# A change to a kernel

A Trainium2 kernel in raw Bass. Each change is traced through the code before it is run; then its result is given, and at the end why.

## The inputs

From the reference program:

~~~python
D_MODEL = 1024
BATCH = 1
SEQ = 256
DEPTH = 2
GRID_W = 64
CTX_LEN = 256
MIX_HALF = D_MODEL // 2
RET_HEADS = 4
RET_DV = MIX_HALF // RET_HEADS
RET_DK = RET_DV // 2
RET_DECAY_BASE = 5
GLA_HEADS = 4
GLA_DV = MIX_HALF // GLA_HEADS
GLA_DK = GLA_DV // 2
GLA_GATE_RANK = 16
GLA_GATE_TAU = 16.0
SCAN_CHUNK = 64
RET_QK = RET_HEADS * RET_DK
RET_V = RET_HEADS * RET_DV
GLA_QK = GLA_HEADS * GLA_DK
GLA_V = GLA_HEADS * GLA_DV
EVEN_SPLITS = (RET_QK, RET_QK, RET_V, RET_V, GLA_QK, GLA_QK, GLA_V, GLA_V, 2 * GLA_GATE_RANK)
EVEN_PROJ = 2 * RET_QK + 2 * RET_V + 2 * GLA_QK + 2 * GLA_V + 2 * GLA_GATE_RANK
ATT_HEAD_DIM = 64
ATT_Q_HEADS = D_MODEL // ATT_HEAD_DIM
ATT_GROUP = 4
ATT_KV_HEADS = ATT_Q_HEADS // ATT_GROUP
WINDOW = 128
ATT_BLOCK = 128
ATT_QW = ATT_Q_HEADS * ATT_HEAD_DIM
ATT_KVW = ATT_KV_HEADS * ATT_HEAD_DIM
ATT_PROJ = ATT_QW + 2 * ATT_KVW
ROPE_BASE = 10000.0
D_FF = 4 * D_MODEL
DEEPNORM_ALPHA = (2.0 * DEPTH) ** 0.25
LN_EPS = 1e-5
RMS_EPS = 1e-6
def setup_inputs(seed=0):
    out = dict(first_inputs(seed))
    for name, value in second_inputs(seed + 1).items():
        if name != "x":
            out[name + "_2"] = value
    return out
def setup_inputs(seed=0):
    import zlib
    import numpy as np
    out = dict(_drawn_inputs(seed))
    spreads = {}
    factors = {'ev_gla_gk_b': 8.0,
     'ev_gla_norm_g': 8.0,
     'od_sink': 8.0,
     'norm1_g_2': 4.004,
     'norm2_g_2': 7.382,
     'lb_logits_2': 7.178,
     'rec_out_g_2': 8.0,
     'q_norm_g_2': 8.0,
     'k_norm_g_2': 8.0,
     'idx_k_norm_g_2': 6.263,
     'idx_k_norm_b_2': 7.14,
     'attn_out_g_2': 8.0,
     'b_rg_2': 8.0,
     'b_re_2': 28.753}
    for name, (base, spread) in spreads.items():
        noise = np.random.default_rng([zlib.crc32(name.encode()), seed]).standard_normal(out[name].shape)
        drawn = base * np.exp(spread * noise) if base else spread * noise
        out[name] = __import__('jax').numpy.asarray(drawn.astype(out[name].dtype))
    for name, factor in factors.items():
        out[name] = (out[name] * factor).astype(out[name].dtype)
    return out
~~~

## The kernel

This version passes the check below. Parts that the changes do not touch are left out, as marked.

~~~python
from contextlib import ExitStack
import numpy as np
import concourse.bass as bass
from concourse import mybir
ALU = mybir.AluOpType
ACT = mybir.ActivationFunctionType
AX = mybir.AxisListType
F32 = mybir.dt.float32
I32 = mybir.dt.int32
P = 128
D = 1024
KC = D // P
T = 256
NT = 4
X0 = 2
DFF = 4 * D
ALPHA = 4.0 ** 0.25
LN_EPS = 1e-5
RMS_EPS = 1e-6
RING = 4
# ... lines 21 to 35 left out
    at = 0
# ... lines 37 to 107 left out
EV_TAKES = {(1, 0): (0, 4), (1, 2): (0, 5), (2, 0): (0, 6), (4, 1): (0, 7), (4, 3): (0, 8), (5, 1): (0, 9),
            (6, 0): (0, 10), (6, 2): (0, 11)}
# ... lines 110 to 115 stand in the diff
    return (i + 3) % RING
def moe_order():
    order = []
    for e in range(NEXP):
        order.append(e)
# ... lines 121 to 127 stand in the diff
def weight_stream():
    def part(name, lo, hi):
        return [(name, c) for c in range(lo, hi)]
    def with_mods(name, n):
        s = []
        for c in range(n):
# ... lines 134 to 140 stand in the diff
    STREAM = weight_stream()
    load_no = {key: n for n, key in enumerate(STREAM)}
# ... lines 143 to 149 left out
    with ExitStack() as ctx:
        def sb(name, shape, dt=F32):
            return ctx.enter_context(nc.sbuf_tensor(name, shape, dt))
        def sem(name):
            return ctx.enter_context(nc.semaphore(name))
        psum = ctx.enter_context(nc.psum_tensor("psum", [P, BANKS, 512], F32))
        wring = sb("wring", [P, RING, KC, 512])
        xres = sb("xres", [P, NT, D])
        wide = sb("wide", [P, KC * 512 + 22 * 256])
        big = sb("big", [P, 16384])
        gate = sb("gate", [P, 2, D])
        lnb = sb("lnb", [P, 2, D])
        const = sb("const", [P, CONST_W])
        cols = sb("cols", [P, 192])
# ... lines 164 to 171 left out
        tmp = wide[:, KC * 512:]
# ... lines 173 to 176 left out
        def region(base, at, *shape):
            n = int(np.prod(shape))
            v = base[:, at:at + n]
            if len(shape) == 1:
                return v
            names = "abcd"[:len(shape)]
            return v.rearrange(f"p ({' '.join(names)}) -> p {' '.join(names)}",
                               **{names[i]: shape[i] for i in range(1, len(shape))})
        CARRY = {(0, 1): 0, (0, 2): 1, (0, 3): 2, (1, 0): 3, (1, 3): 4, (1, 2): 5}
        qkT = region(big, 0, 8, 512)
        vtok = region(big, 4096, NT, D)
        gtok = region(big, 8192, NT, D)
# ... lines 189 to 195 stand in the diff
        exp_gla = region(tmp, 1024, 2, 4, P)
        amask = (region(tmp, 0, 8, P), region(gate[:, :, :].rearrange("p a b -> p (a b)"), 0, 8, P))
        sqb = region(tmp, 1024, 8, P)
# ... lines 199 to 219 left out
        q_raw = region(big, 0, 8, T)
        k_raw = region(big, 2048, 2, T)
        qT = region(big, 2560, 8, T)
        kT = region(big, 4608, 2, 512)
        v1 = region(big, 5632, NT, T)
# ... lines 225 to 293 left out
        ubuf = region(tmp, 5120, 512)
# ... lines 295 to 306 left out
        xn = region(tmp, 0, 2, D)
# ... lines 308 to 325 left out
        place = region(lnb_flat, 1152, 2, NEXP)
# ... lines 327 to 362 left out
        w_landed = [sem(f"w_landed{s}") for s in range(RING)]
        w_used = sem("w_used")
        bank_full = sem("bank_full")
# ... lines 366 to 375 left out
        relu_ready = sem("relu_ready")
# ... lines 377 to 406 left out
        mod_summed = sem("mod_summed")
        sq_ready = sem("sq_ready")
        x_ready = sem("x_ready")
# ... lines 410 to 422 left out
        xn_ready = sem("xn_ready")
# ... lines 424 to 454 left out
        he_ready = sem("he_ready")
# ... lines 456 to 461 stand in the diff
        pick_turned = sem("pick_turned")
# ... lines 463 to 469 left out
        slot_free = {}
        def att_bank(n):
            return psum[:, ATT_BANKS[n], :]
        def att_pair(j):
            return psum[:, ATT_BANKS[2 * j]:ATT_BANKS[2 * j] + 2, :]
# ... lines 475 to 482 stand in the diff
            return bank_freed[bank_no[name] % BANKS]
        def moved(name):
            return freed(name), bank_no[name] // BANKS + 1
        def bank_of(name, n):
            return bank(name).rearrange("p (a n) -> p a n", a=n)
        PARTS = {"mlp0c": (0, 1, 1, 0, 2, 2), "mlp0x": (0, 1, 0, T, 2, 2), "mix1c": (1, 0, 1, 0, 2, 3), "mix1x": (1, 0, 0, T, 2, 3),
# ... lines 489 to 498 left out
        LEADS = {"0c": (0, T, 2), "0x": (T, 2 * T, 2), "1a": (0, P, 4), "1b": (P, 2 * P, 4)}
# ... lines 500 to 511 stand in the diff
            def weights(key):
                i = load_no[key]
                pe.wait_ge(w_landed[slot_of(i)], 16 * (i // RING + 1))
                return wring[:, slot_of(i), :, :]
            def mm(o, a, b, first=True, last=True):
                return nc.tensor.matmul(o, a, b, start=first, stop=last)
# ... lines 518 to 540 left out
            def sum_rows(chunk):
                if chunk is None:
                    return
# ... lines 544 to 550 stand in the diff
                for v in range(vectors(l)):
# ... lines 552 to 561 left out
            def gate_rows(l, half):
                pe.wait_ge(modc_ready, l + 2)
                for c in range(2):
                    for v in ((0, 1) if l == 0 else (1,)):
                        o = claim(f"gate{l}{half}{c}{v}")
                        for j in range(4):
                            col = modc[:, l, 24 * half + 16 + 4 * c + j, 1 - v:2 - v]
# ... lines 569 to 578 stand in the diff
                for b in range(KC // per):
                    o = claim(f"xT{stage}{b}")
                    for j in range(per):
                        k = b * per + j
                        for t in range(n):
                            last = turn(o[:, (j * n + t) * P:(j * n + t + 1) * P], src[:, tiles[t], k * P:(k + 1) * P])
                    last.then_inc(bank_full, 1)
            def wait_h(stage):
                for b in banks_of(stage):
                    pe.wait_ge(*moved(f"xT{stage}{b}"))
# ... lines 589 to 596 left out
            def tokens(name, w, t, width=512, at=0, chunk=None):
                sum_rows(chunk)
                o = claim(name)
                for k in range(KC):
                    last = mm(o[:, 0:width], hT[:, k, t * P:(t + 1) * P], w[:, k, at:at + width], k == 0, k == KC - 1)
                last.then_inc(bank_full, 1)
# ... lines 603 to 625 left out
            def lead(part):
                lo, hi, per = LEADS[part]
# ... lines 628 to 636 left out
            def up_project(l, n):
                release((f"up{l}", 0))
                for c in range(1, 8):
                    w = weights((f"up{l}", c))
# ... lines 641 to 688 stand in the diff
            turn(o[:, 0:96], rows1[0:96, :])
# ... lines 690 to 813 left out
            pe.wait_ge(x_ready, 2)
# ... lines 815 to 818 left out
            pe.wait_ge(x_ready, 4)
            turn_x("mlp0x", xres, (2, 3))
            gate_rows(0, 1)
# ... lines 822 to 852 stand in the diff
                for j in range(2):
                    for k in range(KC):
                        for e in range(2):
                            at = 256 * e + (2 * b + j) * HD
# ... lines 857 to 861 left out
            def rotate(name, src, of):
                for n in of:
# ... lines 864 to 870 stand in the diff
            queries(1, 0)
# ... lines 872 to 878 stand in the diff
            def logits1(s, j):
# ... lines 880 to 934 left out
            def turn_first():
                pe.wait_ge(x_ready, 9)
# ... lines 937 to 940 left out
            pe.wait_ge(x_ready, 10)
            turn_x("mlp1b", xres, (3,))
            gate_rows(1, 1)
# ... lines 944 to 955 stand in the diff
                if t == 1:
                    release(("w_in", c))
# ... lines 958 to 969 left out
            pe.wait_ge(xn_ready, 2)
# ... lines 971 to 995 left out
            def by_heads(name, i, qs, ks):
                for m in range(2):
                    outs = [claim(f"{name}{i}{2 * m + j}") for j in range(2)]
# ... lines 999 to 1209 left out
        def _(sp):
            sp.dma_start(const[:, :], I["const_main"]).then_inc(consts_in, 16)
            for rows, at, src in ((rows1, 40, I["b_mod"][0:1]), (rows1, 88, I["lb_logits_2"]),
                                  (rows2, 0, I["b_mod"][1:2]), (rows2, 48, I["b_ada_2"][0:1])):
                n = src.shape[0] * src.shape[1] // P
                sp.dma_start(rows[at:at + n, :], rows_of(src)).then_inc(rows_in, 16)
            def source(key):
# ... lines 1217 to 1223 left out
                    return m[:, c * 512:(c + 1) * 512]
# ... lines 1225 to 1231 stand in the diff
                    c = EV_ORDER[c]
# ... lines 1233 to 1239 stand in the diff
            def by_halves(w):
                return w.rearrange("p (h c) n -> p h c n", h=2)
# ... lines 1242 to 1248 stand in the diff
                    for k in range(0, KC, 4):
                        sp.dma_start(w13_ring[e % 2][:, w, k:k + 4],
                                     src[0, e].rearrange("(p k) n -> p k n", p=P)[:, k:k + 4]).then_inc(w13_in[e % 2], 16)
            def load_down(e):
                if e < 2:
                    sp.wait_ge(bank_full, full("yT211"))
                else:
                    sp.wait_ge(down_done, AT[e - 2] + 1)
                sp.dma_start(by_halves(w2_ring[:, e % 2]), I["w2_2"][0, e].rearrange("(h p c) n -> p h c n", h=2, c=2)).then_inc(w2_in[e % 2], 16)
            def spill_expert(n):
                if n == 0:
                    sp.wait_ge(table_ready, 1)
                    sp.wait_ge(x_spread, 64)
                    sp.wait_ge(xs_turned, 1)
                return (sp.value_load(table_i[0:1, n:n + 1], min_val=0, max_val=NEXP - 1),
                        sp.value_load(table_i[0:1, SPILLS + n:SPILLS + n + 1], min_val=0, max_val=1))
            def load_spill_up(n):
                e, needed = spill_expert(n)
                if n > 0:
                    sp.wait_ge(up_done, AT[NEXP + n - 1] + 1)
# ... lines 1269 to 1273 left out
            def load_spill_down(n):
                e, needed = spill_expert(n)
                if n > 0:
                    sp.wait_ge(down_done, AT[NEXP + n - 1] + 1)
# ... lines 1278 to 1297 left out
            def step(ins):
                steps[0] += 1
                ins.then_inc(pool_step, 1)
                pool.wait_ge(pool_step, steps[0])
# ... lines 1302 to 1422 left out
        def _(act):
            steps = [0]
            def step(ins):
                steps[0] += 1
                ins.then_inc(act_step, 1)
                act.wait_ge(act_step, steps[0])
            counts = {}
            def signal(ins, s):
                counts[s.name] = counts.get(s.name, 0) + 1
                ins.then_inc(s, 1)
                act.wait_ge(s, counts[s.name])
            def free(ins, name):
                ins.then_inc(freed(name), 1)
                act.wait_ge(*moved(name))
            def f(o, a, func, **kw):
                return nc.scalar.activation(o, a, func, **kw)
# ... lines 1439 to 1441 left out
            act.dma_start(xres[:, 0:2, :], I["ctx"][0].rearrange("(t p) d -> p t d", p=P)).then_inc(x_in, 16)
            act.dma_start(xres[:, 2:4, :], I["x"][0].rearrange("(t p) d -> p t d", p=P)).then_inc(x_in, 16)
            act.wait_ge(bank_full, full("cols"))
            free(f(cols[:, :], bank("cols")[:, 0:192], ACT.Copy), "cols")
            act.wait_ge(*moved("cols"))
# ... lines 1447 to 1457 left out
            def modulate(part):
                l, half, v, at, n, done = PARTS[part]
                act.wait_ge(modc_ready, done)
                if (l, half) == (2, 1):
                    act.wait_ge(modp_in, 16)
                width, per = n * P, 4 // n
                for b in banks_of(part)[0::2]:
                    name = f"xT{part}{b}"
                    act.wait_ge(bank_full, full(name))
                    for j in range(per):
                        k = b * per + j
                        last = f(hT[:, k, at:at + width], bank(name)[:, j * width:(j + 1) * width], ACT.Identity,
                                 bias=shift_of(part, k), scale=scale_of(part, k))
                    free(last, name)
            def move(name, dst, src=None, func=ACT.Copy, **kw):
                act.wait_ge(bank_full, full(name))
                free(f(dst, bank(name) if src is None else src, func, **kw), name)
            def turned(l, t, n):
                dst = (yT, yT1, yT2)[l]
# ... lines 1477 to 1480 left out
            def gates(l, half):
                for c in range(2):
                    for v in ((0, 1) if l == 0 else (1,)):
                        move(f"gate{l}{half}{c}{v}", gate[:, v, c * 512:(c + 1) * 512])
            def relu_lead(part):
                lo, hi, per = LEADS[part]
# ... lines 1487 to 1497 stand in the diff
                move(f"modrow{c}", modrow[:, c, :])
# ... lines 1499 to 1572 left out
            modulate("mlp0x")
# ... lines 1574 to 1587 stand in the diff
                f(eT1[:, s % 2, j, e, :], att_bank(4 + e), ACT.Copy).then_inc(eT_by_act, 1)
# ... lines 1589 to 1598 left out
            def keep_rates(s):
# ... lines 1600 to 1602 left out
                f(rates1[:, s % 2, :], att_bank(7)[:, 0:T], ACT.Copy).then_inc(rates_kept, 1)
# ... lines 1604 to 1621 left out
            modulate("mlp1b")
# ... lines 1623 to 1628 stand in the diff
                for b in range(4):
# ... lines 1630 to 1730 left out
        def _(dve):
            steps = [0]
            v_ = nc.vector
            def step(ins):
                steps[0] += 1
                ins.then_inc(dve_step, 1)
                dve.wait_ge(dve_step, steps[0])
            counts = {}
            def signal(ins, s):
                counts[s.name] = counts.get(s.name, 0) + 1
                ins.then_inc(s, 1)
                dve.wait_ge(s, counts[s.name])
            def free(ins, name):
                ins.then_inc(freed(name), 1)
                dve.wait_ge(*moved(name))
# ... lines 1746 to 1749 left out
            def ready(name):
                dve.wait_ge(bank_full, full(name))
                return bank(name)
            def move(name, dst, src=None):
                ready(name)
                free(v_.tensor_copy(dst, bank(name) if src is None else src), name)
            def sum_mods(name, c, j):
                for l, m in BESIDE[name][c][j:j + 1]:
# ... lines 1758 to 1763 left out
                    for k in range(KC):
                        for v in range(V):
# ... lines 1766 to 1770 left out
                            else:
                                dve.wait_ge(dve_step, steps[0] - (V - 1))
                                ins = v_.scalar_tensor_tensor(acc, w, by, acc, ALU.mult, ALU.add)
# ... lines 1774 to 1780 left out
            def add_row(chunk):
# ... lines 1782 to 1790 left out
                else:
                    ins = v_.tensor_tensor(rows, rows, src, ALU.add)
                free(ins, name)
                dve.sem_inc(rows_added, 1)
            def finish_mod(l, c0, c1):
# ... lines 1796 to 1805 left out
                for half in ((1,) if c0 == 4 else (0, 1)):
# ... lines 1807 to 1810 left out
                    if l == 2:
                        step(ins)
                        gain = cols[:, 24 + 8 * half:32 + 8 * half].unsqueeze(2)
                        ins = v_.tensor_tensor(scales, scales, gain, ALU.mult)
                signal(ins, modc_ready)
            def finish_first(half):
                for c in (half, 2 + half):
# ... lines 1818 to 1820 left out
                    dst = modc[:, 0, 4 * c:4 * c + 4, 0:2]
# ... lines 1822 to 1833 left out
            def modulate(part):
                l, half, v, at, n, done = PARTS[part]
                if (l, half) == (2, 1):
                    dve.wait_ge(modp_in, 16)
                width, per = n * P, 4 // n
                for b in banks_of(part)[1::2]:
                    name = f"xT{part}{b}"
                    ready(name)
                    for j in range(per):
                        k = b * per + j
                        last = v_.tensor_scalar(hT[:, k, at:at + width], bank(name)[:, j * width:(j + 1) * width],
                                                scale_of(part, k), shift_of(part, k), ALU.mult, ALU.add)
                    free(last, name)
            def residual(l, prefix, half_no, tiles, alpha=ALPHA):
                cs = slice(half_no * 512, (half_no + 1) * 512)
                for t in tiles:
                    name = f"{prefix}{half_no}{t}"
# ... lines 1851 to 1871 stand in the diff
                    x = xres[:, t, :]
# ... lines 1873 to 1881 left out
                    dve.wait_ge(x_ready, tiles_done[0])
# ... lines 1883 to 1887 left out
            def rms_row(t, dealt=False):
# ... lines 1889 to 1892 left out
                dst = xn[:, t, :]
                if dealt:
                    dst, x = dst.rearrange("p (k q) -> p k q", k=KC), x.rearrange("p (q k) -> p k q", k=KC)
                signal(v_.tensor_scalar(dst, x, lnr, None, ALU.mult), xn_ready)
            relus_seen = [0]
            def square(name, h, src):
                relus_seen[0] += 1
                dve.wait_ge(relu_ready, relus_seen[0])
                free(v_.tensor_tensor(h, h, src, ALU.mult), name)
            def square_lead(part):
# ... lines 1903 to 1918 stand in the diff
            for b in range(1, KC, 2):
                move(f"xTmix0{b}", hT[:, b, :])
# ... lines 1921 to 1949 left out
            def added(dr, t, slot):
                name = f"kv{t}{dr}"
                dst = carried[:, slot, :] if slot is not None else passing
# ... lines 1953 to 2063 left out
            square_lead("0c")
            sum_mods("up0", 0, 0)
# ... lines 2066 to 2079 stand in the diff
            for name in ("rotk", "rot00", "rot01", "rot10", "rot11"):
                b = int(name[3:], 2) if name != "rotk" else None
                src, dst = (k_raw, kT[:, :, T:2 * T]) if b is None else (q_raw[:, 2 * b:2 * b + 2, :], qT[:, 2 * b:2 * b + 2, :])
# ... lines 2083 to 2085 left out
                for n in ("k1x",) if b is None else (f"q1{b // 2}{b % 2}",):
                    dve.wait_ge(*moved(n))
# ... lines 2088 to 2093 stand in the diff
                gp, i, x = ATT_STEPS[s]
                return a.rearrange("p (g e a) -> p g e a", g=2, e=2)[:, gp, :, 2 * x + j]
# ... lines 2096 to 2142 left out
            sum_mods("up1", 0, 0)
            square_lead("1a")
# ... lines 2145 to 2155 stand in the diff
            for t in range(2):
                name = f"t28{t}"
# ... lines 2158 to 2186 left out
            def top_keys(i, rounds):
                for r in rounds:
# ... lines 2189 to 2193 left out
                    left = work[:, i, 0:KEYS[i]]
# ... lines 2195 to 2218 left out
            def level_diff(n):
# ... lines 2220 to 2222 left out
                if n < len(LEVELS):
                    L = LEVELS[n]
# ... lines 2225 to 2485 left out
~~~

## The check

Each version is built for the chip and then run in the instruction-level simulator with its race detector on. The run must end, and the outputs must be finite and agree with the reference within bounds. A version can fail by a data race, a semaphore race, a deadlock, NaN or inf, wrong values, a read of memory that it has not written, or a refusal by the build. The simulator fills memory that was never written with NaN and refuses most reads of bytes that still belong to an earlier tile.

## Change 1, to the kernel above

~~~diff
--- before.py
+++ after.py
@@ -110,6 +110,11 @@
 def due(name, c, f):
     group = BESIDE[name][c - 1] if c > 0 else []
     return group[f // 2] if f in (0, 2) and f // 2 < len(group) else None
+DOWN_PAIRS = {0: ((2, 3), (0, 1)), 1: ((2, 3),)}
+DOWN_STEPS = 8
+FIRST_STEP = {0: 0, 1: 2 * DOWN_STEPS}
+HELD = 4
+PRODUCTS = ("11", "12", "s4", "s1", "s2", "s3", "22")
 def vectors(l):
     return 2 if l < 2 else 1
 def slot_of(i):
@@ -121,7 +126,7 @@
         if e % 2 == 1 and e // 2 < SPILLS:
             order.append(NEXP + e // 2)
     return order
-ATT_BANKS = (0, 1, 6, 7, 2, 3, 4, 5)
+ATT_BANKS = (4, 5, 6, 7, 0, 1, 2, 3)
 ATT_STEPS = [(gp, i, x) for gp in range(2) for i in range(2) for x in range(2)]
 MOD_FIRST = (0, 2, 1, 3)
 W_IN_ORDER = (8, 7, 1, 0, 4, 5, 6, 2, 3)
@@ -134,7 +139,7 @@
             s += [(name, c)] + [(f"mod{l}", m) for l, m in BESIDE[name][c]]
         return s
     return ([("mod0", c) for c in MOD_FIRST] + with_mods("ev_in", 7) + part("out0", 0, 2)
-            + with_mods("up0", 8) + part("down0", 0, 8) + [("od_qkv", c) for c in (2, 0, 1)]
+            + with_mods("up0", 8) + part("down0", 0, 16) + [("od_qkv", c) for c in (2, 0, 1)]
             + part("out1", 0, 2) + with_mods("up1", 8) + part("down1", 0, 8)
             + [("w_in", c) for c in W_IN_ORDER] + part("out2", 0, 2))
 def build(nc, I, out):
@@ -189,7 +194,13 @@
         qd = region(big, 12288, 8, 512)
         kd = qkT
         yT = region(big, 0, KC, 512)
-        h1T = region(big, 0, 32, 512)
+        h1s = (region(big, 0, 32, 512), region(big, 0, 32, T))
+        wt1 = (region(wide, 0, 2, 512), region(big, 8192, 2, 512))
+        wt2 = (region(wide, 1024, 2, 512), region(big, 9216, 2, 512))
+        wt4 = ([region(tmp, 512, 2, 512)], [region(big, 10240 + 1024 * a, 2, 512) for a in range(HELD)])
+        asum = region(tmp, 2048, 2, 3, 2, P)
+        p11, q_sum, e_sum = (region(tmp, 3584 + 512 * a, 512) for a in range(3))
+        ps1 = (region(tmp, 0, 512), region(big, 14336, 512))
         rows1 = region(big, 0, P)
         rows2 = region(big, P, P)
         exp_ret = region(tmp, 0, 2, 4, P)
@@ -456,6 +467,12 @@
         he_turned = sem("he_turned")
         heT_ready = sem("heT_ready")
         down_done = sem("down_done")
+        asum_ready = sem("asum_ready")
+        wt_ready = sem("wt_ready")
+        wt1_used = sem("wt1_used")
+        wt2_used = sem("wt2_used")
+        wt4_used = sem("wt4_used")
+        product_full = sem("product_full")
         ysb_ready = sem("ysb_ready")
         y_stored = [sem(f"y_stored{a}") for a in range(3)]
         pick_ready = sem("pick_ready")
@@ -475,8 +492,31 @@
         ROWS_DMAS = 9
         L2_DMAS = 8
         bank_no = {}
+        full_no = {}
         def full(name):
-            return bank_no[name] + 1
+            return full_no[name] + 1
+        def step_no(l, p, s):
+            return FIRST_STEP[l] + DOWN_STEPS * p + s
+        def step_place(n):
+            l = 1 if n >= FIRST_STEP[1] else 0
+            return l, (n - FIRST_STEP[l]) // DOWN_STEPS, (n - FIRST_STEP[l]) % DOWN_STEPS
+        def product_of(name, n):
+            return product_full, len(PRODUCTS) * (n // DOWN_STEPS) + PRODUCTS.index(name) + 1
+        def used(name, n):
+            if n % DOWN_STEPS == DOWN_STEPS - 1:
+                return product_of(name, n)
+            sem_of = {"s1": wt1_used, "s2": wt2_used, "22": wt4_used}[name]
+            return sem_of, (DOWN_STEPS - 1) * (n // DOWN_STEPS) + n % DOWN_STEPS + 1
+        def tile_columns(l, t):
+            return slice((t - (X0 if l else 0)) * P, (t - (X0 if l else 0) + 1) * P)
+        def hidden(l, s, half):
+            at = 8 * (s // 2) + 2 * (s % 2) + 4 * half
+            return slice(at, at + 2)
+        def rows_of_half(s, half):
+            at = 2 * (s % 2) + 4 * half
+            return slice(at, at + 2)
+        def down_key(l, p, s, cols):
+            return f"down{l}", 8 * p + 2 * (s // 2) + cols
         def bank(name):
             return psum[:, bank_no[name] % BANKS, :]
         def freed(name):
@@ -500,12 +540,15 @@
         block = ctx.enter_context(nc.Block())
         @block.tensor
         def _(pe):
-            count, uses = [0], [0]
-            def claim(name):
+            count, fulls = [0], [0]
+            def claim(name, summed=False):
                 i = count[0]
                 count[0] += 1
                 assert name not in bank_no
                 bank_no[name] = i
+                if not summed:
+                    full_no[name] = fulls[0]
+                    fulls[0] += 1
                 if i >= BANKS:
                     pe.wait_ge(bank_freed[i % BANKS], i // BANKS)
                 return psum[:, i % BANKS, :]
@@ -544,7 +587,7 @@
                 l, m = chunk
                 n = SUMMED.index(chunk)
                 done = sum(vectors(x) for x, _ in SUMMED[:n + 1])
-                slot_free[load_no[(f"mod{l}", m)]] = (mod_summed, done)
+                slot_free[load_no[(f"mod{l}", m)]] = [(mod_summed, done)]
                 pe.wait_ge(mod_summed, done)
                 o = claim(f"mod{l}_{m}")
                 at = CONST_COLS["row"][0] + 31 - m
@@ -569,10 +612,7 @@
                             last = mm(o[:, j * P:(j + 1) * P], col.to_broadcast([P, P]), ident)
                         last.then_inc(bank_full, 1)
             def release(key):
-                slot_free[load_no[key]] = (bank_full, count[0])
-            def release_on_use(key):
-                uses[0] += 1
-                slot_free[load_no[key]] = (w_used, uses[0])
+                slot_free[load_no[key]] = [(bank_full, fulls[0])]
             def turn_x(stage, src, tiles):
                 n = len(tiles)
                 per = 4 // n
@@ -641,48 +681,53 @@
                     for f in range(4):
                         features(f"up{l}{4 * c + f}", w, f, 0, n, due(f"up{l}", c, f))
                     release((f"up{l}", c))
-            def down_products(l, half, o, t, i, g):
-                w = weights((f"down{l}", 4 * half + g))
-                for c in range(KC):
-                    last = mm(o, h1T[:, g * KC + c, i * P:(i + 1) * P], w[:, c, :], g == 0 and c == 0, g == 3 and c == KC - 1)
-                if g == 3:
-                    last.then_inc(bank_full, 1)
-                return last
-            def down_first(l, tiles):
-                pe.wait_ge(*moved(f"up{l}31"))
+            def down_step(l, p, s, outs, names):
+                n = step_no(l, p, s)
+                a, b = (tile_columns(l, t) for t in DOWN_PAIRS[l][p])
+                w0, w1 = (wring[:, slot_of(load_no[down_key(l, p, s, c)]), :, :] for c in range(2))
+                h, sums = h1s[l], asum[:, n % 2]
+                for name in names:
+                    if s == 0:
+                        outs[name] = claim(f"down{l}{p}{name}", True)
+                    if name == "11":
+                        if s % 2 == 0:
+                            weights(down_key(l, p, s, 0))
+                        left, right = h[:, hidden(l, s, 0), a], w0[:, rows_of_half(s, 0), :]
+                    elif name == "12":
+                        left, right = h[:, hidden(l, s, 1), a], w0[:, rows_of_half(s, 1), :]
+                    elif name == "s4":
+                        if s % 2 == 0:
+                            weights(down_key(l, p, s, 1))
+                        pe.wait_ge(asum_ready, n + 1)
+                        left, right = sums[:, 2], w1[:, rows_of_half(s, 1), :]
+                    elif name == "s1":
+                        pe.wait_ge(wt_ready, 4 * n + 1)
+                        left, right = sums[:, 0], wt1[l]
+                    elif name == "s2":
+                        pe.wait_ge(wt_ready, 4 * n + 3)
+                        left, right = sums[:, 1], wt2[l]
+                    elif name == "s3":
+                        pe.wait_ge(wt_ready, 4 * n + 2)
+                        left, right = h[:, hidden(l, s, 0), b], w1[:, rows_of_half(s, 0), :]
+                    else:
+                        pe.wait_ge(wt_ready, 4 * n + 4)
+                        left, right = h[:, hidden(l, s, 1), b], wt4[l][s % len(wt4[l])]
+                    for j in range(2):
+                        last = mm(outs[name], left[:, j, :], right[:, j, :], s == 0 and j == 0, s == DOWN_STEPS - 1 and j == 1)
+                    if s == DOWN_STEPS - 1:
+                        last.then_inc(product_full, 1)
+                    elif name == "s1":
+                        last.then_inc(wt1_used, 1)
+                    elif name == "s2":
+                        last.then_inc(wt2_used, 1)
+                    elif name == "22":
+                        last.then_inc(wt4_used, 1)
+                if s % 2 == 1:
+                    slot_free[load_no[down_key(l, p, s, 0)]] = [used("s2", n), (wt_ready, 4 * n + 4)]
+                    slot_free[load_no[down_key(l, p, s, 1)]] = [used("22", n)]
+            def down_begin(l):
+                pe.wait_ge(*moved(f"up{l}5"))
                 turn_rows(l + 1)
-                outs = [claim(f"down{l}0{t}") for t in tiles]
-                for g in range(4):
-                    for i, t in enumerate(tiles):
-                        last = down_products(l, 0, outs[i], t, i, g)
-                    if g < 3:
-                        last.then_inc(w_used, 1)
-                        release_on_use((f"down{l}", g))
-                release((f"down{l}", 3))
-            def last_products(h):
-                o = claim(f"down113{h}")
-                for g in range(4):
-                    w = weights(("down1", 4 + g))
-                    for c in range(KC):
-                        last = mm(o[:, 0:T], h1T[:, g * KC + c, P:2 * P], w[:, c, h * T:(h + 1) * T],
-                                  g == 0 and c == 0, g == 3 and c == KC - 1)
-                    if h == 1 and g < 3:
-                        last.then_inc(w_used, 1)
-                        release_on_use(("down1", 4 + g))
-                last.then_inc(bank_full, 1)
-                if h == 1:
-                    release(("down1", 7))
-            def down_second(l, tiles, i):
-                t = tiles[i]
-                o = claim(f"down{l}1{t}")
-                for g in range(4):
-                    last = down_products(l, 1, o, t, i, g)
-                    if i == len(tiles) - 1:
-                        if g < 3:
-                            last.then_inc(w_used, 1)
-                            release_on_use((f"down{l}", 4 + g))
-                        else:
-                            release((f"down{l}", 4 + g))
             pe.wait_ge(consts_in, 16)
             pe.wait_ge(rows_in, ROWS_DMAS * 16)
             o = claim("cols")
@@ -822,31 +867,24 @@
             wait_h("mlp0x")
             lead("0x")
             up_project(0, 2 * T)
-            down_first(0, range(NT))
-            for t in range(NT - 1):
-                down_second(0, range(NT), t)
+            down_begin(0)
+            for p in range(2):
+                outs = {}
+                for s in range(DOWN_STEPS - p):
+                    down_step(0, p, s, outs, PRODUCTS)
+            down_step(0, 1, DOWN_STEPS - 1, outs, PRODUCTS[0:5])
             pe.wait_ge(x_ready, 6)
-            turn_x("mix1c", xres, (0, 1))
-            down_second(0, range(NT), NT - 1)
-            wait_h("mix1c")
-            w = weights(("od_qkv", 2))
+            turn_x("mix1x", xres, (2, 3))
+            down_step(0, 1, DOWN_STEPS - 1, outs, PRODUCTS[5:])
             def keys1(name, lo):
+                w = weights(("od_qkv", 2))
                 o = claim(name)
                 for p in range(2):
                     for k in range(KC):
                         last = mm(o[:, p * T:(p + 1) * T], w[:, k, p * P:(p + 1) * P], hT[:, k, lo:lo + T], k == 0, k == KC - 1)
                 last.then_inc(bank_full, 1)
-            keys1("k1c", 0)
-            for t in range(2):
-                tokens(f"v1{t}", w, t, T, T)
-            pe.wait_ge(x_ready, 8)
-            turn_x("mix1x", xres, (2, 3))
-            gate_rows(1, 0)
-            wait_h("mix1x")
-            keys1("k1x", T)
-            for t in range(2, NT):
-                tokens(f"v1{t}", w, t, T, T)
-            release(("od_qkv", 2))
+            def values_of(t):
+                tokens(f"v1{t}", weights(("od_qkv", 2)), t, T, T)
             def queries(p, b):
                 w = weights(("od_qkv", p))
                 o = claim(f"q1{p}{b}")
@@ -864,7 +902,14 @@
                     pe.wait_ge(*moved(n))
                 o = claim(name)
                 mm(o, cst("perm"), src).then_inc(bank_full, 1)
+            wait_h("mix1x")
+            keys1("k1x", T)
+            for t in range(2, NT):
+                values_of(t)
             queries(0, 0)
+            pe.wait_ge(x_ready, 8)
+            turn_x("mix1c", xres, (0, 1))
+            gate_rows(1, 0)
             rotate("rotk", k_raw, ("k1x",))
             queries(0, 1)
             rotate("rot00", q_raw[:, 0:2, :], ("q100",))
@@ -872,7 +917,12 @@
             rotate("rot01", q_raw[:, 2:4, :], ("q101",))
             queries(1, 1)
             rotate("rot10", q_raw[:, 4:6, :], ("q110",))
+            wait_h("mix1c")
+            keys1("k1c", 0)
             rotate("rot11", q_raw[:, 6:8, :], ("q111",))
+            for t in range(2):
+                values_of(t)
+            release(("od_qkv", 2))
             for b in range(BANKS):
                 pe.wait_ge(bank_freed[b], (count[0] - 1 - b) // BANKS + 1)
             assert all((count[0] + n) % BANKS in ATT_BANKS[0:4] for n in range(2)), count[0] % BANKS
@@ -944,12 +994,17 @@
             wait_h("mlp1b")
             lead("1b")
             up_project(1, T)
-            down_first(1, (2, 3))
-            down_second(1, (2, 3), 0)
-            last_products(0)
-            pe.wait_ge(xn_ready, 1)
-            turn_x("mix2a", xn, (0,))
-            last_products(1)
+            down_begin(1)
+            outs = {}
+            for s in range(DOWN_STEPS):
+                down_step(1, 0, s, outs, PRODUCTS[0:5] if s >= DOWN_STEPS - HELD else PRODUCTS)
+            for s in range(DOWN_STEPS - HELD, DOWN_STEPS):
+                down_step(1, 0, s, outs, PRODUCTS[5:6])
+            for s in range(DOWN_STEPS - HELD, DOWN_STEPS):
+                if s == DOWN_STEPS - 2:
+                    pe.wait_ge(xn_ready, 1)
+                    turn_x("mix2a", xn, (0,))
+                down_step(1, 0, s, outs, PRODUCTS[6:7])
             wait_h("mix2a")
             def token_part(c, t):
                 tokens(f"t2{c}{t}", weights(("w_in", c)), t, 512 if c < 8 else 72)
@@ -1225,7 +1280,7 @@
                 if name.startswith("up"):
                     return I["mlp_w1"][l][:, c * 512:(c + 1) * 512]
                 if name.startswith("down"):
-                    half, g = c // 4, c % 4
+                    g, half = c // 2 % 4, c % 2
                     return I["mlp_w2"][l][g * D:(g + 1) * D, half * 512:(half + 1) * 512]
                 m = {"ev_in": I["ev_w_in"], "od_qkv": I["od_w_qkv"], "w_in": I["w_in_2"]}[name][0]
                 if name == "ev_in":
@@ -1233,7 +1288,8 @@
                 return m[:, c * 512:min((c + 1) * 512, m.shape[1])]
             for i, key in enumerate(STREAM):
                 if i >= RING:
-                    sp.wait_ge(*slot_free[i - RING])
+                    for wait in slot_free[i - RING]:
+                        sp.wait_ge(*wait)
                 src = source(key)
                 sp.dma_start(wring[:, slot_of(i), :, 0:src.shape[1]],
                              src.rearrange("(k p) n -> p k n", p=P)).then_inc(w_landed[slot_of(i)], 16)
@@ -1242,7 +1298,8 @@
             def load_up(e):
                 if e < 2:
                     for w in range(2):
-                        sp.wait_ge(*slot_free[len(STREAM) + 2 * e + w - RING])
+                        for wait in slot_free[len(STREAM) + 2 * e + w - RING]:
+                            sp.wait_ge(*wait)
                 else:
                     sp.wait_ge(up_done, AT[e - 2] + 1)
                 for w, src in enumerate((I["w1_2"], I["w3_2"])):
@@ -1487,11 +1544,11 @@
                 for b in range(4 // per):
                     name = f"up{part}{b}"
                     act.wait_ge(bank_full, full(name))
-                    signal(f(h1T[:, b * per:(b + 1) * per, lo:hi], bank_of(name, per), ACT.Relu), relu_ready)
+                    signal(f(h1s[int(part[0])][:, b * per:(b + 1) * per, lo:hi], bank_of(name, per), ACT.Relu), relu_ready)
             def relus(l, n):
                 for i in range(4, 32):
                     act.wait_ge(bank_full, full(f"up{l}{i}"))
-                    signal(f(h1T[:, i, 0:n], bank(f"up{l}{i}")[:, 0:n], ACT.Relu), relu_ready)
+                    signal(f(h1s[l][:, i, 0:n], bank(f"up{l}{i}")[:, 0:n], ACT.Relu), relu_ready)
             for b in range(0, KC, 2):
                 move(f"xTmix0{b}", hT[:, b, :])
             for c in MOD_FIRST[0:3]:
@@ -1574,14 +1631,24 @@
             gates(0, 1)
             relu_lead("0x")
             relus(0, 512)
+            def keep_products(l, p):
+                n = step_no(l, p, DOWN_STEPS - 1)
+                for name, dst in (("11", p11), ("s1", ps1[l])):
+                    act.wait_ge(*product_of(name, n))
+                    free(f(dst, bank(f"down{l}{p}{name}"), ACT.Copy), f"down{l}{p}{name}")
+            def keep_queries(p, b):
+                move(f"q1{p}{b}", q_raw[:, 4 * p + 2 * b:4 * p + 2 * b + 2, :], bank_of(f"q1{p}{b}", 2))
+            keep_products(0, 0)
+            keep_products(0, 1)
+            modulate("mix1x")
+            move("k1x", k_raw[:, :, :], bank_of("k1x", 2))
+            keep_queries(0, 0)
             modulate("mix1c")
+            gates(1, 0)
+            keep_queries(0, 1)
+            keep_queries(1, 0)
+            keep_queries(1, 1)
             move("k1c", kT[:, :, 0:T], bank_of("k1c", 2))
-            modulate("mix1x")
-            gates(1, 0)
-            move("k1x", k_raw[:, :, :], bank_of("k1x", 2))
-            for p in range(2):
-                for b in range(2):
-                    move(f"q1{p}{b}", q_raw[:, 4 * p + 2 * b:4 * p + 2 * b + 2, :], bank_of(f"q1{p}{b}", 2))
             def keep_eT(s, j, e):
                 m = 2 * s + j
                 act.wait_ge(eT_full, 2 * m + e + 1)
@@ -1623,6 +1690,7 @@
             gates(1, 1)
             relu_lead("1b")
             relus(1, 256)
+            keep_products(1, 0)
             def index_half(t):
                 move(f"f27{t}", iqT[:, :, t * P:(t + 1) * P], bank_of(f"f27{t}", 4))
             def index_parts(i):
@@ -1851,21 +1919,14 @@
                     gv = 0 if t < X0 else 1
                     for v in ((0, 1) if l == 0 else (1,)):
                         dve.wait_ge(*moved(f"gate{l}{0 if prefix.startswith('out') else 1}{half_no}{v}"))
-                    if name == "down113":
-                        for h in range(2):
-                            ready(f"{name}{h}")
-                            at = 512 + h * T
-                            free(v_.tensor_tensor(ubuf[:, h * T:(h + 1) * T], bank(f"{name}{h}")[:, 0:T],
-                                                  gate[:, gv, at:at + T], ALU.mult), f"{name}{h}")
-                    else:
-                        ready(name)
-                        free(v_.tensor_tensor(ubuf, bank(name), gate[:, gv, cs], ALU.mult), name)
-                        dve.wait_ge(*moved(name))
+                    ready(name)
+                    free(v_.tensor_tensor(ubuf, bank(name), gate[:, gv, cs], ALU.mult), name)
+                    dve.wait_ge(*moved(name))
                     step(v_.scalar_tensor_tensor(xres[:, t, cs], xres[:, t, cs], alpha, ubuf, ALU.mult, ALU.add))
             def residual_norm(l, prefix, t):
-                for half in ((0, 1) if prefix == "out" else (1,)):
+                for half in range(2):
                     residual(l, f"{prefix}{l}", half, (t,))
-                layer_norm(2 * l + (prefix == "down"), (t,))
+                layer_norm(2 * l, (t,))
             def layer_norm(n, tiles):
                 dve.wait_ge(ln_in, 32 * (n + 1))
                 for t in tiles:
@@ -1903,16 +1964,92 @@
                 lo, hi, per = LEADS[part]
                 for b in range(4 // per):
                     name = f"up{part}{b}"
-                    square(name, h1T[:, b * per:(b + 1) * per, lo:hi], bank_of(name, per))
+                    square(name, h1s[int(part[0])][:, b * per:(b + 1) * per, lo:hi], bank_of(name, per))
             def squares(l, n):
                 for i in range(4, 32):
                     name = f"up{l}{i}"
                     if due(f"up{l}", i // 4, i % 4) is not None:
                         add_row(due(f"up{l}", i // 4, i % 4))
-                    square(name, h1T[:, i, 0:n], bank(name)[:, 0:n])
+                    square(name, h1s[l][:, i, 0:n], bank(name)[:, 0:n])
                     if i % 2 == 1:
                         sum_mods(f"up{l}", i // 4, i % 4 // 2)
-                finish_mod(l + 1, 0, 12)
+            def token_sums(n):
+                l, p, s = step_place(n)
+                a, b = (tile_columns(l, t) for t in DOWN_PAIRS[l][p])
+                h, sums = h1s[l], asum[:, n % 2]
+                a11, a12 = h[:, hidden(l, s, 0), a], h[:, hidden(l, s, 1), a]
+                a21, a22 = h[:, hidden(l, s, 0), b], h[:, hidden(l, s, 1), b]
+                if n - 2 >= FIRST_STEP[l]:
+                    dve.wait_ge(*used("s2", n - 2))
+                step(v_.tensor_tensor(sums[:, 0], a22, a21, ALU.subtract))
+                step(v_.scalar_tensor_tensor(sums[:, 1], a11, -1.0, sums[:, 0], ALU.mult, ALU.subtract))
+                v_.tensor_tensor(a21, a11, a21, ALU.subtract)
+                signal(v_.scalar_tensor_tensor(sums[:, 2], sums[:, 1], -1.0, a12, ALU.mult, ALU.subtract), asum_ready)
+            def down_halves(n):
+                l, p, s = step_place(n)
+                return [wring[:, slot_of(load_no[down_key(l, p, s, c)]), :, :] for c in range(2)]
+            def weight_sums_begin(n):
+                l, p, s = step_place(n)
+                if s % 2 == 0:
+                    for c in range(2):
+                        i = load_no[down_key(l, p, s, c)]
+                        dve.wait_ge(w_landed[slot_of(i)], 16 * (i // RING + 1))
+                w0, w1 = down_halves(n)
+                top, low = rows_of_half(s, 0), rows_of_half(s, 1)
+                if n > FIRST_STEP[l]:
+                    dve.wait_ge(*used("s1", n - 1))
+                signal(v_.tensor_tensor(wt1[l], w0[:, top, :], w1[:, top, :], ALU.add), wt_ready)
+                signal(v_.tensor_tensor(w1[:, top, :], w1[:, top, :], w1[:, low, :], ALU.add), wt_ready)
+            def weight_sum_2(n):
+                l, p, s = step_place(n)
+                w0, w1 = down_halves(n)
+                if n > FIRST_STEP[l]:
+                    dve.wait_ge(*used("s2", n - 1))
+                signal(v_.tensor_tensor(wt2[l], wt1[l], w1[:, rows_of_half(s, 1), :], ALU.add), wt_ready)
+            def weight_sum_4(n):
+                l, p, s = step_place(n)
+                w0, w1 = down_halves(n)
+                if n - len(wt4[l]) >= FIRST_STEP[l]:
+                    dve.wait_ge(*used("22", n - len(wt4[l])))
+                signal(v_.tensor_tensor(wt4[l][s % len(wt4[l])], wt2[l], w0[:, rows_of_half(s, 1), :], ALU.add), wt_ready)
+            def sums_of_step(n, more=True):
+                weight_sums_begin(n)
+                weight_sum_2(n)
+                weight_sum_4(n)
+                if more:
+                    token_sums(n + 1)
+            def product(l, p, name):
+                dve.wait_ge(*product_of(name, step_no(l, p, DOWN_STEPS - 1)))
+                return bank(f"down{l}{p}{name}")
+            def add_product(l, p, name, dst, other):
+                free(v_.tensor_tensor(dst, other, product(l, p, name), ALU.add), f"down{l}{p}{name}")
+                dve.wait_ge(*moved(f"down{l}{p}{name}"))
+            def gated(l, t, half, src, op):
+                gv = 0 if t < X0 else 1
+                cs = slice(half * 512, (half + 1) * 512)
+                for v in ((0, 1) if l == 0 else (1,)):
+                    dve.wait_ge(*moved(f"gate{l}1{half}{v}"))
+                step(v_.tensor_tensor(ubuf, src, gate[:, gv, cs], ALU.mult))
+                step(v_.scalar_tensor_tensor(xres[:, t, cs], xres[:, t, cs], ALPHA, ubuf, ALU.mult, op))
+            def first_left(l, p):
+                dve.wait_ge(*moved(f"down{l}{p}11"))
+                add_product(l, p, "12", e_sum, p11)
+                gated(l, DOWN_PAIRS[l][p][0], 0, e_sum, ALU.add)
+            def first_right_begin(l, p):
+                dve.wait_ge(*moved(f"down{l}{p}s1"))
+                add_product(l, p, "s4", e_sum, ps1[l])
+            def first_right(l, p):
+                add_product(l, p, "s2", q_sum, p11)
+                step(v_.tensor_tensor(e_sum, e_sum, q_sum, ALU.add))
+                gated(l, DOWN_PAIRS[l][p][0], 1, e_sum, ALU.subtract)
+            def second_right(l, p):
+                add_product(l, p, "s3", q_sum, q_sum)
+                step(v_.tensor_tensor(e_sum, q_sum, ps1[l], ALU.add))
+                gated(l, DOWN_PAIRS[l][p][1], 1, e_sum, ALU.subtract)
+            def second_left(l, p):
+                add_product(l, p, "22", e_sum, q_sum)
+            def second_left_end(l, p):
+                gated(l, DOWN_PAIRS[l][p][1], 0, e_sum, ALU.add)
             signal(v_.memset(vec32, 0.0), vec32_zero)
             dve.wait_ge(csilu_ready, 1)
             v_.tensor_copy(vec32[:, :, 0:2], csilu[:, 0:16].rearrange("p (v k) -> p k v", v=2)).then_inc(vec32_ready, 1)
@@ -2066,14 +2203,41 @@
             square_lead("0x")
             sum_mods("up0", 0, 1)
             squares(0, 2 * T)
-            residual(0, "down0", 0, range(NT))
-            for t in range(NT - 1):
-                residual_norm(0, "down", t)
+            token_sums(0)
+            sums_of_step(0)
+            finish_mod(1, 0, 12)
+            for n in range(1, DOWN_STEPS):
+                sums_of_step(n)
+            n = DOWN_STEPS
+            first_left(0, 0)
+            weight_sums_begin(n)
+            first_right_begin(0, 0)
+            first_right(0, 0)
+            weight_sum_2(n)
+            second_right(0, 0)
+            second_left(0, 0)
+            weight_sum_4(n)
+            second_left_end(0, 0)
+            token_sums(n + 1)
+            sums_of_step(n + 1)
+            layer_norm(1, (2,))
+            sums_of_step(n + 2)
+            layer_norm(1, (3,))
+            for n in range(DOWN_STEPS + 3, 2 * DOWN_STEPS):
+                sums_of_step(n, n < 2 * DOWN_STEPS - 1)
+            first_left(0, 1)
+            first_right_begin(0, 1)
+            first_right(0, 1)
+            modulate("mix1x")
+            second_right(0, 1)
+            second_left(0, 1)
+            second_left_end(0, 1)
+            layer_norm(1, (0, 1))
+            def keep_values(t):
+                move(f"v1{t}", v1[:, t, :], bank(f"v1{t}")[:, 0:T])
+            for t in range(2, NT):
+                keep_values(t)
             modulate("mix1c")
-            residual_norm(0, "down", NT - 1)
-            modulate("mix1x")
-            for t in range(NT):
-                move(f"v1{t}", v1[:, t, :], bank(f"v1{t}")[:, 0:T])
             dve.wait_ge(rope_in, 16)
             cos = rope[:, 0:1, :].to_broadcast([P, 2, T])
             sin = rope[:, 1:2, :].to_broadcast([P, 2, T])
@@ -2088,6 +2252,8 @@
                 step(v_.tensor_tensor(src, src, cos, ALU.mult))
                 dve.wait_ge(*moved(name))
                 signal(v_.tensor_tensor(dst, src, rt3, ALU.add), roped)
+            for t in range(2):
+                keep_values(t)
             dve.wait_ge(sink_in, 16)
             step(v_.tensor_scalar(nsink, sinkb, -1.0, None, ALU.mult))
             def heads_of(a, s, j):
@@ -2145,11 +2311,22 @@
             square_lead("1b")
             sum_mods("up1", 0, 1)
             squares(1, T)
-            residual(1, "down1", 0, (2, 3))
-            residual_norm(1, "down", 2)
+            n = FIRST_STEP[1]
+            token_sums(n)
+            sums_of_step(n)
+            finish_mod(2, 0, 12)
+            for s in range(1, DOWN_STEPS):
+                sums_of_step(n + s, s < DOWN_STEPS - 1)
+            first_left(1, 0)
+            first_right_begin(1, 0)
+            first_right(1, 0)
+            layer_norm(3, (2,))
             rms_row(0)
+            second_right(1, 0)
             modulate("mix2a")
-            residual_norm(1, "down", 3)
+            second_left(1, 0)
+            second_left_end(1, 0)
+            layer_norm(3, (3,))
             rms_row(1)
             modulate("mix2b")
             dve.wait_ge(ikn_in, 32)
~~~

### Trace

1. Hunks in order.
- Constants: `DOWN_PAIRS`, `DOWN_STEPS = 8`, `FIRST_STEP`, `HELD = 4`, seven `PRODUCTS`. `ATT_BANKS` is permuted. down0 streams 16 loads.
- Buffers: `h1s` (layer 1 has stride T), `wt1`, `wt2`, `wt4`, `asum`, `p11`, `q_sum`, `e_sum`, `ps1`, placed in wide, tmp and big.
- Six semaphores are added. `full_no` is split from `bank_no`, and `slot_free` holds lists.
- PE: `down_step` replaces the plain products, with a layer 0 tail, a reordered qkv section, and a layer 1 tail with held steps.
- SP: source order and list waits. ACT: `keep_products` and reordered moves. DVE: sums, combinations and a moved `finish_mod`.

2. Is the seven-product algebra right? `token_sums` gives sums0 = A22-A21, sums1 = -A11-A22+A21, a21 := A11-A21, and sums2 = A11+A22-A21-A12. The weights give wt1 = B11+B12, w1 top := B12+B22, wt2 = B11+B12+B22, wt4 = wt2+B21.
- Left of the first tile: "11"+"12" = A11B11+A12B21.
- Right of the first: s4+s1+s2+11 has B11 coefficient 0, B12 coefficient -A11 and B22 coefficient -A12. `gated(..., ALU.subtract)` restores the sign.
- Right of the second: s3+s2+11+s1 = -(A21B12+A22B22), also subtracted.
- Left of the second: s2+11+s3+22 = A21B11+A22B21, added. All four quadrants come out right.

3. Indices. `hidden(0,0,0)` is 0:2 and half 1 is 4:6. At s=3 they are 10:12 and 14:16, and at s=7 they are 26:28 and 30:32. `rows_of_half` uses the same offsets inside group g = s//2. Key 8p+2(s//2)+cols reads `g, half = c // 2 % 4, c % 2`, so cols is the output half and p=1 reloads the same data. Eight extra loads leave `(i+3)%4` unchanged for later loads.

4. Spaces. `asum` is 2*3*2*128 = 1536 columns, tmp 2048 to 3584. p11, q_sum and e_sum end at 5120, where `ubuf` begins, and tmp ends at 5632. In layer 0 `wt4` is tmp 512 to 1536 and ps1 is 0 to 512. In layer 1 the hidden block ends at big 8192, the sums reach 14336 and ps1 ends at 14848, below 16384. `xn` is tmp 0 to 2048 and misses every layer 1 buffer. No overlap shows here.

5. Counters. `wt_ready` grows by four per step in the order wt1, w1 top, wt2, wt4, matching 4n+1, +2, +3, +4. `wt1_used` counts seven per pass: n=6 asks 7, n=8 asks 8, n=16 asks 15. At n=7, 15 and 23, `used` turns to `product_full`, whose numbers run to 7, 14 and 21 in the order of issue, held tail included. `token_sums` runs once for each n from 0 to 23: 8 comes from `sums_of_step(7)`, 9 from the explicit call, and 16 begins layer 1.

6. Does `moved(f"up{l}5")` instead of up31 let PE read unfinished h? At s=0, "11" reads blocks 0,1 and "12" reads 4,5. DVE squares the lead and then 4 and 5 in order, so that wait covers them. "s4" then waits `asum_ready` 1, which follows all of `squares`. Later steps are covered. `turn_rows` also loses the up31 wait; its body is left out, so its own wait cannot be read.

7. In-place writes. a21 is overwritten after the step that read it, and its only PE reader, s3, waits 4n+2, a later signal on the strictly FIFO DVE. w1 top is overwritten after wt1 has been signalled, and s3 is again its only PE reader; "s4" reads w1 low. `sums[:, n%2]` is rewritten after s2 of n-2, the last of s4, s1, s2.

8. Weight slots. w0 readers are 11, 12 and DVE for wt1 and wt4; the list holds both s2 and 4n+4. w1 readers are s4, s3 and DVE; "22" follows s3 on PE and waits 4n+4. In layer 1, s3 for s=4..7 is delayed, but the release uses "22", which is later still. With four `wt4` slots, s=7 needs "22" of s=3, already issued undelayed. Loads for s=6,7 also need only that one. No cycle forms.

9. Banks, layer 0. Let products of p=0 take X..X+6 and p=1 take X+7..X+13. "12" of p=1 reuses p=0 "11" (freed by ACT), "s4" reuses "12" (`first_left`), "s1" reuses "s4", "s2" reuses "s1", "s3" reuses "s2" (`first_right`), and "22" reuses "s3" (`second_right`). Before those, DVE waits only for p=0 products, landed weights and the gates, which ACT moved before `relu_lead("0x")`. This chain ends.

10. The attention assert. Old claims from the down phase were 8+16+9 = 33; now they are 14+25 = 39, six more. Old residues 6, 7, 0 become 4, 5, 6, all satisfying `ATT_BANKS[0:4]` = 4,5,6,7. Layer 1 goes from 5 claims to 7, so the total is +14 from layer 0 with -8 old, i.e. 6+2 = 8: later bank numbers are unchanged. Pairs stay adjacent. Which logical attention banks the two early claims meet may differ; those lines are left out.

11. wt1 and wt2 of layer 0 live in hT. Could `modulate("mix1x")` overwrite live sums? The turn is issued after s2 of n=15, which waited 4n+3. ACT's first bank writes k=0,1 (wt1, dead) and then k=4,5. Only `weight_sum_4(15)` may still read wt2 at k=2,3, and those are written by DVE itself, later. PE's s3 and "22" read neither. The race closes.

12. p11 and ps1 reuse. ACT overwrites them for p=1 after product 11 of n=15. PE reached it only after `wt_ready` of step 14, past DVE's `second_right(0, 0)`. q_raw and k_raw overwrite h only after k1x or a query fills, which follows "22" on PE.

13. Layer 1 tail. `xn_ready` 1 needs s2 of s=7, issued before the held parts, and DVE's wt4 of n=23 needs only n=19. mix2a takes the bank before "11" and the bank of "11"; both are freed in time. DVE's `second_right` needs s3, issued before that turn.

14. Operands. The DVE additions use SBUF, with one PSUM input at most. The down products' matmul outputs are 512 fp32 in one bank, within the limit of the Trainium skill's PSUM page, and here each has one open group per bank. Fp32 cancellation costs some rounding only.

15. Weighing. Every printed dependency closes. The riskiest access is the delayed s3 and "22" reading w1 and wt4, closed by `[used("22", n)]` and `used("22", n - len(wt4[l]))`. What stays open is unprinted users of tmp while layer 0 runs, and the body of `turn_rows`. The forecast is a pass.

Verdict before the run: it passes the check (chance of passing: 73 in 100).

### Result

The version passed the check. It also gave the right result on a Trainium2 chip.

## Why change 1 passed

A near version was refused by the build:

~~~text
AssertionError: 5
  line 2660, in kernel: build(nc, aps, out)
  line 541, in build: @block.tensor
  line 928, in _: assert all((count[0] + n) % BANKS in ATT_BANKS[0:4] for n in range(2)), count[0] % BANKS
~~~

From that version to this one:

~~~diff
--- before.py
+++ after.py
@@ -127,5 +127,5 @@
             order.append(NEXP + e // 2)
     return order
-ATT_BANKS = (0, 1, 6, 7, 2, 3, 4, 5)
+ATT_BANKS = (4, 5, 6, 7, 0, 1, 2, 3)
 ATT_STEPS = [(gp, i, x) for gp in range(2) for i in range(2) for x in range(2)]
 MOD_FIRST = (0, 2, 1, 3)
@@ -498,5 +498,5 @@
         def step_no(l, p, s):
             return FIRST_STEP[l] + DOWN_STEPS * p + s
-        def place(n):
+        def step_place(n):
             l = 1 if n >= FIRST_STEP[1] else 0
             return l, (n - FIRST_STEP[l]) // DOWN_STEPS, (n - FIRST_STEP[l]) % DOWN_STEPS
@@ -1975,5 +1975,5 @@
                         sum_mods(f"up{l}", i // 4, i % 4 // 2)
             def token_sums(n):
-                l, p, s = place(n)
+                l, p, s = step_place(n)
                 a, b = (tile_columns(l, t) for t in DOWN_PAIRS[l][p])
                 h, sums = h1s[l], asum[:, n % 2]
@@ -1987,8 +1987,8 @@
                 signal(v_.scalar_tensor_tensor(sums[:, 2], sums[:, 1], -1.0, a12, ALU.mult, ALU.subtract), asum_ready)
             def down_halves(n):
-                l, p, s = place(n)
+                l, p, s = step_place(n)
                 return [wring[:, slot_of(load_no[down_key(l, p, s, c)]), :, :] for c in range(2)]
             def weight_sums_begin(n):
-                l, p, s = place(n)
+                l, p, s = step_place(n)
                 if s % 2 == 0:
                     for c in range(2):
@@ -2002,5 +2002,5 @@
                 signal(v_.tensor_tensor(w1[:, top, :], w1[:, top, :], w1[:, low, :], ALU.add), wt_ready)
             def weight_sum_2(n):
-                l, p, s = place(n)
+                l, p, s = step_place(n)
                 w0, w1 = down_halves(n)
                 if n > FIRST_STEP[l]:
@@ -2008,5 +2008,5 @@
                 signal(v_.tensor_tensor(wt2[l], wt1[l], w1[:, rows_of_half(s, 1), :], ALU.add), wt_ready)
             def weight_sum_4(n):
-                l, p, s = place(n)
+                l, p, s = step_place(n)
                 w0, w1 = down_halves(n)
                 if n - len(wt4[l]) >= FIRST_STEP[l]:
~~~

The easiest place to break was the bank count before attention. From the down projection to the assert, layer 0 claimed 33 banks before: 8 products, 8 for mix1c and mix1x, 2 gates, 6 keys and values, 4 queries and 5 rotations. Now it claims 14 + 25 = 39, with `turn_rows` left out of both counts. The builder assert requires the next two banks, `(count[0] + n) % BANKS`, to lie in `ATT_BANKS[0:4]`.

The near version kept `(0, 1, 6, 7, ...)`. Its message prints 5, so the next two banks are 5 and 6, and 5 is not in that set. `ATT_BANKS = (4, 5, 6, 7, 0, 1, 2, 3)` admits both. Six more claims also imply an old residue of 7, whose banks 7 and 0 the old tuple allowed.

The near version also had `def place(n)` in the scope that already holds `place = region(lnb_flat, 1152, 2, NEXP)`. `step_place` removes that rebinding. Its effect was not run, because the assert stopped the build first.

For the data, `wt_ready` at `4 * n + 2` guards the in-place w1 sum. The `used(...)` waits guard the reused sums, and the list in `slot_free` holds a weight slot until both PE and DVE have finished with it.

The trace in hindsight. Step 10 decided the near fault. Its 33 and 39 recount correctly, and old residues 6, 7 and 0 do become 4, 5 and 6, all admitted by the new tuple. The message's 5 fits the middle case. Steps 2, 5, 8 and 9 recount correctly too: the algebra, the counters, the slot waits and the bank chain.

Step 11 rests on the left-out declaration of hT. Steps 6 and 10 left open the body of `turn_rows` and which attention banks the early claims meet, and step 15 left open unprinted users of tmp. The passing check found no fault there in this version, and the chip run separately gave the right result. The trace did not mention the name `place`; the passing version does not have that fault.

To carry over. When a change alters how many PSUM banks are claimed before code with a fixed bank tuple, recount the claims modulo 8 against the assert, and check that a new helper does not rebind an existing name in the same scope.
